# A change to a kernel

A Trainium2 kernel in raw Bass for eight cores. Each change is traced through the code before it is run; then its result is given, and at the end why.

## The inputs

From the reference program:

~~~python
D_MODEL = 1024
BATCH = 32
SEQ = 256
DEPTH = 2
DEC_BATCH = 4
DEC_SEQ = 1024
GRID_W = 64
W_MIX = D_MODEL
W_RET = 3 * D_MODEL // 8
H_RET = 6
DK_RET = W_RET // H_RET
DV_RET = W_RET // H_RET
W_SSD = 3 * D_MODEL // 8
P_SSD = 64
H_SSD = W_SSD // P_SSD
N_SSD = 128
G_SSD = 2
SSD_CONV = 4
CONV_CH = W_SSD + 2 * G_SSD * N_SSD
W_LRU = W_MIX - W_RET - W_SSD
LRU_BLOCKS = 4
LRU_BW = W_LRU // LRU_BLOCKS
LRU_CONV = 4
LRU_C = 8.0
D_FF = ((8 * D_MODEL // 3 + 127) // 128) * 128
FFN_CONV = 3
CHUNK = 64
ROPE_BASE = 10000.0
EPS = 1e-6
IN_DIM = 4 * W_RET + W_SSD + CONV_CH + H_SSD + 2 * W_LRU
F32 = jnp.float32
def setup_inputs(seed: int = 0) -> dict:
    key = jax.random.key(seed)
    ks = jax.random.split(key, 40)
    nrm = lambda k, shape, s: jax.random.normal(k, shape, F32) * s
    gain = lambda k, shape: 1.0 + nrm(k, shape, 0.02)
    g0 = 1.0 - 2.0 ** (-5.0 - jnp.arange(H_RET, dtype=F32))
    ret_base = jnp.log(g0) - jnp.log1p(-g0)
    dt0 = jnp.exp(jax.random.uniform(ks[16], (DEPTH, 2, H_SSD), F32, math.log(1e-3), math.log(1e-1)))
    u0 = jax.random.uniform(ks[26], (DEPTH, 2, W_LRU), F32, 0.9, 0.999)
    a0 = u0 ** (1.0 / LRU_C)
    return {
        "x_prompt": nrm(ks[0], (BATCH, SEQ, D_MODEL), 1.0),
        "x_sample": nrm(ks[1], (DEC_BATCH, DEC_SEQ, D_MODEL), 1.0),
        "c": nrm(ks[2], (DEC_BATCH, D_MODEL), 1.0),
        "c_ctx": nrm(ks[3], (D_MODEL,), 1.0),
        "state_ret": nrm(ks[4], (DEC_BATCH, DEPTH, 2, H_RET, DK_RET, DV_RET), 1.0),
        "state_ssd": nrm(ks[5], (DEC_BATCH, DEPTH, 2, H_SSD, N_SSD, P_SSD), 0.1),
        "state_lru": nrm(ks[6], (DEC_BATCH, DEPTH, 2, W_LRU), 0.5),
        "w_ada": nrm(ks[7], (DEPTH, D_MODEL, 6 * D_MODEL), 0.5 * D_MODEL ** -0.5),
        "b_ada": nrm(ks[8], (DEPTH, 6 * D_MODEL), 0.01),
        "norm1_g": gain(ks[9], (DEPTH, D_MODEL)),
        "norm2_g": gain(ks[10], (DEPTH, D_MODEL)),
        "w_in": nrm(ks[11], (DEPTH, D_MODEL, IN_DIM), D_MODEL ** -0.5),
        "ret_decay": ret_base + nrm(ks[12], (DEPTH, 2, H_RET), 0.1),
        "ret_norm_g": gain(ks[13], (DEPTH, W_RET)),
        "ssd_conv_w": nrm(ks[14], (DEPTH, SSD_CONV, CONV_CH), SSD_CONV ** -0.5),
        "ssd_conv_b": nrm(ks[15], (DEPTH, CONV_CH), 0.01),
        "ssd_dt_bias": dt0 + jnp.log(-jnp.expm1(-dt0)),
        "ssd_a_log": jnp.log(jax.random.uniform(ks[17], (DEPTH, 2, H_SSD), F32, 1.0, 16.0)),
        "ssd_d": gain(ks[18], (DEPTH, H_SSD)),
        "ssd_norm_g": gain(ks[19], (DEPTH, W_SSD)),
        "lru_conv_w": nrm(ks[20], (DEPTH, LRU_CONV, W_LRU), LRU_CONV ** -0.5),
        "lru_conv_b": nrm(ks[21], (DEPTH, W_LRU), 0.01),
        "lru_w_a": nrm(ks[22], (DEPTH, 2, LRU_BLOCKS, LRU_BW, LRU_BW), LRU_BW ** -0.5),
        "lru_b_a": nrm(ks[23], (DEPTH, 2, W_LRU), 0.01),
        "lru_w_x": nrm(ks[24], (DEPTH, 2, LRU_BLOCKS, LRU_BW, LRU_BW), LRU_BW ** -0.5),
        "lru_b_x": nrm(ks[25], (DEPTH, 2, W_LRU), 0.01),
        "lru_lambda": jnp.log(a0) - jnp.log1p(-a0),
        "w_out": nrm(ks[27], (DEPTH, W_MIX, D_MODEL), W_MIX ** -0.5),
        "ffn_w_up": nrm(ks[28], (DEPTH, D_MODEL, 2 * D_FF), D_MODEL ** -0.5),
        "ffn_conv_w": nrm(ks[29], (DEPTH, FFN_CONV, 2 * D_FF), FFN_CONV ** -0.5),
        "ffn_conv_b": nrm(ks[30], (DEPTH, 2 * D_FF), 0.01),
        "ffn_w_down": nrm(ks[31], (DEPTH, D_FF, D_MODEL), D_FF ** -0.5),
        "final_norm_g": gain(ks[32], (D_MODEL,)),
    }
~~~

## The kernel

This version passes the check below. Parts that the changes do not touch are left out, as marked.

~~~python
import numpy as np
from contextlib import ExitStack
import concourse.bass as bass
import concourse.mybir as mybir
from concourse.bass_utils import run_bass_kernel_spmd
F32 = mybir.dt.float32
BF16 = mybir.dt.bfloat16
AF = mybir.ActivationFunctionType
ALU = mybir.AluOpType
AX = mybir.AxisListType
D = 1024
L = 2
NSEG = 6
SEGT = 256
T = NSEG * SEGT
# ... lines 16 to 20 left out
W_LRU = 256
# ... lines 22 to 27 stand in the diff
PK_FCW, PK_FCB, PK_RDEC, PK_DTB, PK_ALOG, PK_SSDD = 128, 260, 304, 322, 334, 346
NPK = 352
CT_P, CT_N, CT_I, CT_E, NCT = 0, 384, 768, 1280, 1284
def piece_list():
    pl = []
    for i in range(12):
        pl.append((("ada", i), "w_ada", i * 512, 512, D))
    for pi, nm in enumerate(("q", "k", "v", "g")):
# ... lines 36 to 41 left out
    for fc in range(8):
# ... lines 43 to 47 left out
    for fc in range(8):
# ... lines 49 to 52 left out
    for (name, srcn, col0, ncols, K) in piece_list():
# ... lines 54 to 65 left out
    def tick(self, name, *key, by=1):
        sem = self.sem(name)
        self.count[name] += by
        assert (name, key) not in self.value, (name, key)
        self.value[name, key] = self.count[name]
        return sem, by
# ... lines 72 to 74 left out
    def at(self, name, *key):
        return self.sem(name), (self.known[name, key] if self.known else 1)
# ... lines 77 to 79 left out
    def wait_ge(self, sem, value):
        if value > self.met.get(id(sem), 0):
            self.met[id(sem)] = value
            self.e.wait_ge(sem, value)
class Arena:
    def __init__(self, nc, base=16512, limit=229344):
        self.nc, self.base, self.top, self.limit, self.n, self.peak = nc, base, base, limit, 0, base
    def alloc(self, name, shape, dt):
        nbytes = int(np.prod(shape[1:])) * (4 if dt == F32 else 2)
        off = (self.top + 31) // 32 * 32
        assert off + nbytes <= self.limit, f"SBUF overflow allocating {name}: {off + nbytes}"
        self.top = off + nbytes
        self.peak = max(self.peak, self.top)
        self.n += 1
        return self.nc.alloc_sbuf_tensor_at(f"{name}_{self.n}", list(shape), dt, offset=off)
    def mark(self):
        return self.top
    def release(self, m):
        self.top = m
def bc(ap, shape):
    return ap.to_broadcast(list(shape))
class Obj:
    pass
def emit(known):
    nc = bass.Bass("TRN2", target_bir_lowering=False)
    din = lambda name, shape: nc.dram_tensor(name, list(shape), F32, kind="ExternalInput").ap()
    dout = lambda name, shape: nc.dram_tensor(name, list(shape), F32, kind="ExternalOutput").ap()
    xT_d = din("xT", [D, T])
# ... lines 108 to 117 left out
    ctab_d = din("ctab", [128, NCT])
    POFF, WTOT = piece_offsets()
    wpk_d = din("wpk", [L, 128, WTOT])
# ... lines 121 to 124 left out
    with ExitStack() as st:
        M = Marks(nc, st, known)
        at, tick = M.at, M.tick
        AR = Arena(nc)
        pd = [st.enter_context(nc.psum_tensor(f"psd{i}", [128, 1024], F32)) for i in range(4)]
        ps = [pd[i // 2][:, (i % 2) * 512:(i % 2 + 1) * 512] for i in range(8)]
        xT = AR.alloc("xT", [128, 8, T], F32)
# ... lines 132 to 144 stand in the diff
        rmask = AR.alloc("rmask", [128, 6, 384], F32)
# ... lines 146 to 151 left out
        epsT = AR.alloc("epsT", [128, 1], F32)
        quarter = AR.alloc("quarter", [128, 1], F32)
# ... lines 154 to 159 stand in the diff
        top = AR.mark()
# ... lines 161 to 163 left out
        def layout(nseg):
# ... lines 165 to 190 left out
            proj = AR.mark()
# ... lines 192 to 227 left out
            proj = AR.mark()
# ... lines 229 to 242 left out
            AR.release(top)
            Z.Sbf = AR.alloc("Sbfs", [128, nch, 2, 384], BF16)
            B.ssd = Z
# ... lines 246 to 281 stand in the diff
        def stage_end(q, e, me, *k):
            if me != "sp":
                e.drain().then_inc(*tick(f"end_{me}", *k))
            for other in ("pe", "act", "dve", "pool"):
                if other != me:
                    q.wait_ge(*at(f"end_{other}", *k))
            for o in OUTS if k[-1] in ("retscan", "ssdscan", "lru") else ():
                if me == "sp":
                    M.note(o, "end", *k)
                q.wait_ge(*at(o, "end", *k))
# ... lines 292 to 296 left out
        def sp_ret(q, e, l, g, R, seg0, nseg):
            ntok = nseg * SEGT
            if g == 0:
                for d in range(2):
                    e.dma_start(out=R.S0[:, d, :], in_=s0ret_d[l, d]).then_inc(*tick("ld_s0", l, g, "ret", d, by=16))
                for i in range(2):
                    e.dma_start(out=R.rope[i][:], in_=rope_d[i, seg0 * SEGT:seg0 * SEGT + ntok, :].rearrange("(c p) f -> p c f", p=128)).then_inc(*tick("ld_rope", l, i, by=16))
            for n in range(nseg):
                q.wait_ge(*(at("dve_rS", l, n) if g == 0 else at("act_kv", l, g, n)))
                for d in range(2):
                    s = n if d == 0 or g == 1 else nseg - 1 - n
# ... lines 308 to 330 stand in the diff
                sp_ret(q, e, l, g, B.ret, seg0, nseg)
                stage_end(q, e, "sp", l, g, "retscan")
                q.wait_ge(*at("dve_lst", l, g))
                e.dma_start(out=olru_d[l, :, seg0:seg0 + nseg, :], in_=B.lru.lst[:]).then_inc(*tick("out_lru", l, g, by=16))
                stage_end(q, e, "sp", l, g, "lru")
                for d in range(2):
                    e.dma_start(out=B.ssd.S0[:, d, :], in_=s0ssd_d[l, d]).then_inc(*tick("ld_s0", l, g, "ssd", d, by=16))
                stage_end(q, e, "sp", l, g, "ssdproj")
                for n in range(1, nch, 2):
                    q.wait_ge(*at("dve_S", l, g, n, "new"))
                    for d in range(2):
# ... lines 342 to 348 stand in the diff
                    q.wait_ge(*at("dve_yo", tb, kc))
                    e.dma_start(out=yT_d[kc * 128:(kc + 1) * 128, tb * 512:(tb + 1) * 512], in_=yo[:, kc % 2, :]).then_inc(*tick(f"yout{kc % 2}", tb, kc, by=16))
            q.wait_ge(*at("yout0", 2, 6))
# ... lines 352 to 358 stand in the diff
                for kc in range(8):
                    q.wait_ge(*at("act_sq", *k, tb, kc))
                    if kc == 0 and tb > 0:
                        q.wait_ge(*at("act_rstd", *k, tb - 1))
                    ins = e.matmul(out=ps[1][:, :], lhsT=onesb[:], rhs=sq[:, kc, :], start=(kc == 0), stop=(kc == 7))
                    ins.then_inc(*tick("pe_sumsq", *k, tb, kc))
        def pe_ret(q, e, l, g, R, hT, nseg):
# ... lines 366 to 375 left out
            for pi, nm in enumerate(("q", "k", "v")):
                wv, wi = pe_piece(q, l, g, (nm,))
                for c in range(nch):
# ... lines 379 to 382 left out
                    for kc in range(8):
                        ins = e.matmul(out=ps[i % 5][:, 0:384], lhsT=chunk(hT, kc, c), rhs=wv[:, kc, :], start=(kc == 0), stop=(kc == 7))
                    ins.then_inc(*tick("pe_rp", *K, i))
# ... lines 386 to 391 stand in the diff
            for n in range(nseg):
                kv = pd[n % 2]
# ... lines 394 to 396 left out
                for fc in range(3):
                    f = slice(fc * 128, (fc + 1) * 128)
                    for jb in range(2):
                        c = 2 * n + jb
                        ins = e.matmul(out=kv[:, fc * 256:(fc + 1) * 256], lhsT=R.Ktok[:, c, f], rhs=R.Vs[:, c % 4, :, f], start=(jb == 0), stop=(jb == 1))
                ins.then_inc(*tick("pe_rkv", *K, n))
            for i in range(3 * ntb):
                fc, tb = divmod(i, ntb)
                if i >= 3:
                    q.wait_ge(*at("act_rg", *K, i - 3))
                for kc in range(8):
                    ins = e.matmul(out=ps[4 + i % 3].rearrange("p (a b) -> p a b", a=2), lhsT=wv[:, kc, fc * 128:(fc + 1) * 128], rhs=hT[:, kc, 2 * tb:2 * tb + 2, 1:257], start=(kc == 0), stop=(kc == 7))
# ... lines 409 to 421 left out
            def variance(y):
# ... lines 423 to 425 left out
                e.matmul(out=ps[5], lhsT=blk64[:], rhs=R.sq[y % 2][:], start=True, stop=True).then_inc(*tick("pe_rvar", *K, y))
            scores(0)
            for x in range(12 * ntb):
                tb, fc, s2, hp = x // 12, x // 4 % 3, x // 2 % 2, x % 2
                y, s = x // 4, 2 * tb + s2
# ... lines 431 to 436 stand in the diff
                for jb in range(2):
# ... lines 438 to 448 left out
        def pe_lru(q, e, l, g, U, hT, nseg):
            ntb = nseg // 2
            K = (l, g)
            wv, wi = pe_piece(q, l, g, ("lru",))
# ... lines 453 to 479 left out
        def pe_ssdproj(q, e, l, g, Z, hT, nseg):
            nch, ntb = nseg * 2, nseg // 2
            K = (l, g)
            wv, wi = pe_piece(q, l, g, ("dt",))
# ... lines 484 to 488 left out
            wv, wi = pe_piece(q, l, g, ("z",))
# ... lines 490 to 512 left out
            for x in range(7 * ntb):
                fc, p = divmod(x, ntb)
                if fc % 4 == 0 and p == 0:
                    wv, wi = pe_piece(q, l, g, ("xbc", fc // 4))
# ... lines 517 to 530 left out
        def pe_ssdscan(q, e, l, g, Z, nch):
# ... lines 532 to 562 left out
            for c in range(nch):
# ... lines 564 to 576 left out
                for h in range(6):
# ... lines 578 to 580 left out
                    ins = e.matmul(out=ps[3 + c % 2][:, oc], lhsT=ssdDI[:, h, :], rhs=Z.XS[:, c, oc], start=False, stop=True)
                ins.then_inc(*tick("pe_so", *K, c))
# ... lines 583 to 588 stand in the diff
            q.wait_ge(*at("ld_pool", "onesb"))
# ... lines 590 to 604 stand in the diff
                pe_ret(q, e, l, g, B.ret, hT, nseg)
                stage_end(q, e, "pe", l, g, "retscan")
                pe_lru(q, e, l, g, B.lru, hT, nseg)
                stage_end(q, e, "pe", l, g, "lru")
# ... lines 609 to 612 left out
                for fc in range(8):
                    wv, wi = pe_piece(q, l, g, ("out", fc))
                    for tb in range(ntb):
                        i = fc * ntb + tb
                        if i >= 5:
                            q.wait_ge(*at("dve_res1", l, g, i - 5))
# ... lines 619 to 627 stand in the diff
                    for j in range(4 if pi < 5 else 2):
                        for p in range(ntb):
                            for vg, (wv, wi) in enumerate(wvs):
# ... lines 631 to 639 left out
                for fc in range(8):
                    wv, wi = pe_piece(q, l, g, ("dn", fc))
# ... lines 642 to 655 left out
        def act_norm(q, e, k, bufs3, ntb, seg0, hT, Ax, sh0):
            sq, rstd, tmpx = bufs3 if len(bufs3) == 3 else (*bufs3, None)
            for tb in range(ntb):
                t0 = (seg0 + 2 * tb) * SEGT
                for kc in range(8):
                    if tb > 0:
                        q.wait_ge(*at("pe_sumsq", *k, tb - 1, kc))
                    e.activation(out=sq[:, kc, :], in_=xT[:, kc, t0:t0 + 512], func=AF.Square).then_inc(*tick("act_sq", *k, tb, kc))
                q.wait_ge(*at("pe_sumsq", *k, tb, 7))
                if tb > 0:
                    q.wait_ge(*at("dve_tmpx" if hT is not None else "dve_yo", *((*k, tb - 1, 7) if hT is not None else (tb - 1, 7))))
                e.activation(out=rstd[:], in_=ps[1][:, :], func=AF.Ln, scale=1.0 / D, bias=epsT[:]).then_inc(*tick("act_lnms", *k, tb))
                q.wait_ge(*at("act_lnms", *k, tb))
# ... lines 669 to 675 stand in the diff
            if l > 0:
# ... lines 677 to 680 left out
            q.wait_ge(*at("ld_tab", l))
# ... lines 682 to 684 left out
            e.activation(out=rcd[:].rearrange("p a b -> p (a b)"), in_=retla[:, l, 12:18], func=AF.Exp, scale=256.0).then_inc(*tick("act_tab", l, "dec"))
            q.wait_ge(*at("dve_tab", l, 5))
# ... lines 687 to 818 left out
        def act_ssdscan(q, e, l, g, Z, nch, seg0):
# ... lines 820 to 842 left out
            for c in range(nch):
# ... lines 844 to 859 left out
                e.activation(out=Z.un[c % 2][:], in_=u, func=AF.Copy, scale=Z.ss[:, 0:1]).then_inc(*tick("act_un", *K, c))
            out(nch - 1)
        def act_program(e):
            q = Lane(e)
            q.wait_ge(*at("ld_c", "cT", 7))
            e.activation(out=scT[:], in_=cTf[:], func=AF.Silu).then_inc(*tick("act_scT"))
            e.activation(out=tmp12[:], in_=pk[:, :, PK_RDEC:PK_RDEC + 18], func=AF.Exp, scale=-1.0).then_inc(*tick("act_set", 0))
            q.wait_ge(*at("act_set", 0))
            e.activation(out=tmp12[:], in_=tmp12[:], func=AF.Ln, bias=1.0).then_inc(*tick("act_set", "ret"))
            e.activation(out=ssdA[:], in_=pk[:, :, PK_ALOG:PK_ALOG + 12], func=AF.Exp).then_inc(*tick("act_set", "ssd"))
            e.activation(out=tmp4[:], in_=pk[:, :, PK_LLAM:PK_LLAM + 4], func=AF.Exp, scale=-1.0).then_inc(*tick("act_set", 1))
# ... lines 871 to 885 stand in the diff
                stage_end(q, e, "act", l, g, "retscan")
                act_lru(q, e, l, g, B.lru, nseg)
                stage_end(q, e, "act", l, g, "lru")
                act_ssdproj(q, e, l, g, B.ssd, nseg)
# ... lines 890 to 897 stand in the diff
                        for vg in range(2):
# ... lines 899 to 904 left out
                            e.activation(out=ua[:], in_=pair(pd[u % 3])[:, :, 1:257], func=AF.Identity, scale=pk[:, l, wc:wc + 1], bias=pk[:, l, wb:wb + 1]).then_inc(*tick("act_utap", l, g, u))
# ... lines 906 to 910 left out
        def dve_norm(q, e, k, bufs3, ntb, seg0):
            for tb in range(ntb):
                t0 = (seg0 + 2 * tb) * SEGT
                q.wait_ge(*at("act_rstd", *k, tb))
# ... lines 915 to 925 stand in the diff
                q.wait_ge(*at("dve_tab", l, "p", h))
                e.scalar_tensor_tensor(out=rmask[:, h, :], in0=bufs[0].ctab[:, CT_N:CT_N + 384], scalar=retla[:, l, 6 + h:7 + h], in1=rmask[:, h, :], op0=ALU.mult, op1=ALU.add).then_inc(*tick("dve_tab", l, h))
# ... lines 928 to 940 stand in the diff
# ... lines 941 to 1008 left out
            for x in range(12 * ntb):
# ... lines 1010 to 1013 left out
                e.tensor_tensor(out=R.A[x % 3][:], in0=ps[x % 3].rearrange("p (a b) -> p a b", a=2), in1=bass.AP(rmask, h * 384 + 128, [[6 * 384, 128], [-128, 2], [1, 256]]), op=ALU.mult).then_inc(*tick("dve_rA", *K, x))
# ... lines 1015 to 1020 stand in the diff
            e.tensor_tensor(out=h[:, :, 1:nseg, 0], in0=h[:, :, 0:nseg - 1, 256], in1=bc(lk8, [128, 8, nseg - 1]), op=ALU.mult)
            for r in range(right):
                ins = e.tensor_tensor(out=h[:, :, 0:nseg - 1, 257 + r], in0=h[:, :, 1:nseg, 1 + r], in1=bc(lk8, [128, 8, nseg - 1]), op=ALU.mult)
# ... lines 1024 to 1102 left out
        def dve_ssdscan(q, e, l, g, Z, seg0, nseg):
# ... lines 1104 to 1136 left out
            for c in range(nch):
# ... lines 1138 to 1144 left out
                e.tensor_tensor(out=t[:, 0, :], in0=ps[3 + c % 2][:, 0:384], in1=t[:, 0, :], op=ALU.add).then_inc(*tick("dve_st", *K, c, 1))
                q.wait_ge(*at("dve_st", *K, c, 1))
                e.tensor_tensor(out=t[:, 0, :], in0=t[:, 0, :], in1=t[:, 1, :], op=ALU.add).then_inc(*tick("dve_st", *K, c, 2))
# ... lines 1148 to 1151 left out
        def dve_residual(q, e, l, g, seg0, ntb, prod, done, bank, col0):
            for fc in range(8):
                for tb in range(ntb):
# ... lines 1155 to 1161 stand in the diff
            e.memset(ap=blk64[0:64, 0:64], constant=1.0 / 64)
# ... lines 1163 to 1170 left out
            q.wait_ge(*at("act_set", "lru"))
# ... lines 1172 to 1193 stand in the diff
                dve_norm(q, e, (l, g, 1), B.n1, ntb, seg0)
                dve_halo(q, e, B.hT, l, g, seg0, nseg, 2, "dve_halo1", at("act_h", l, g, 1, ntb - 1, 7))
# ... lines 1196 to 1199 left out
                stage_end(q, e, "dve", l, g, "lru")
                dve_ssdproj(q, e, l, g, B.ssd, seg0, nseg)
                stage_end(q, e, "dve", l, g, "ssdproj")
# ... lines 1203 to 1209 stand in the diff
                dve_halo(q, e, B.h2T, l, g, seg0, nseg, 1, "dve_halo2", at("act_h", l, g, 2, ntb - 1, 7))
# ... lines 1211 to 1214 left out
                for fc in range(22):
                    for p in range(ntb):
                        i = fc * ntb + p
                        for vg in range(2):
# ... lines 1219 to 1224 left out
                            e.scalar_tensor_tensor(out=ua[:], in0=u3[:, :, 2:258], scalar=pk[:, l, wc + 2:wc + 3], in1=ua[:], op0=ALU.mult, op1=ALU.add).then_inc(*tick("dve_up", l, g, u))
# ... lines 1226 to 1230 left out
            rstd = fin[1]
            for tb in range(3):
                q.wait_ge(*at("act_rstd", "f", 0, 0, tb))
                for kc in range(8):
# ... lines 1235 to 1240 stand in the diff
            e.memset(ap=R.KTp[:], constant=0.0)
            e.memset(ap=R.Vp[:], constant=0.0)
# ... lines 1243 to 1249 stand in the diff
                if c >= 4:
                    q.wait_ge(*at("pe_rkv", *K, c // 2 - 2))
# ... lines 1252 to 1257 stand in the diff
                for s in range(nseg):
                    if s >= 2:
                        q.wait_ge(*at("pe_rin", l, 12 * ((s - 2) // 2) + 4 * 2 + 2 * (s % 2) + 1))
# ... lines 1261 to 1266 stand in the diff
            q.wait_ge(*at("dve_dte", *K))
# ... lines 1268 to 1285 left out
        def pool_program(e):
            q = Lane(e)
            for l in range(L):
                for j in range(8):
# ... lines 1290 to 1304 stand in the diff
                load_upto(q, e, l, g, ("z",))
                stage_end(q, e, "pool", l, g, "lru")
                load_upto(q, e, l, g, ("out", 1))
                stage_end(q, e, "pool", l, g, "ssdproj")
# ... lines 1309 to 1319 stand in the diff
            block.scalar(act_program)
# ... lines 1321 to 1369 left out
def prep_inputs(inp):
# ... lines 1371 to 1374 left out
    for l in range(L):
        for (name, srcn, col0, ncols, K) in piece_list():
            o, nk, _ = offs[name]
# ... lines 1378 to 1380 left out
    pk = np.zeros((L, 128, NPK), np.float32)
# ... lines 1382 to 1389 left out
        for fc in range(7):
# ... lines 1391 to 1393 left out
        for fc in range(2):
# ... lines 1395 to 1401 left out
        for fc in range(44):
# ... lines 1403 to 1469 left out
    B, SQ = 32, 256
# ... lines 1471 to 1489 left out
~~~

## The check

Each version is built for the chip and then run in the instruction-level simulator with its race detector on. The run must end, and the outputs must be finite and agree with the reference within bounds. A version can fail by a data race, a semaphore race, a deadlock, NaN or inf, wrong values, a read of memory that it has not written, or a refusal by the build. The simulator fills memory that was never written with NaN and refuses most reads of bytes that still belong to an earlier tile.

## Change 1, to the kernel above

~~~diff
--- before.py
+++ after.py
@@ -22,6 +22,7 @@
 D_FF = 2816
 IN_DIM = 3334
 EPS = 1e-6
+EXTRA = 204768
 GROUPS = ((0, 4), (4, 2))
 PK_N1, PK_N2, PK_BADA, PK_RNG, PK_SNG = 0, 8, 16, 64, 67
 PK_SCW, PK_SCB, PK_LCW, PK_LCB, PK_LBA, PK_LBX, PK_LLAM = 70, 98, 105, 113, 115, 119, 123
@@ -132,13 +133,13 @@
         pk = AR.alloc("pk", [128, L, NPK], F32)
         pkf = AR.alloc("pkf", [128, 8], F32)
         flags = AR.alloc("flags", [128, 32], F32)
-        cmat = AR.alloc("cmat", [128, 6, 128], F32)
+        cmat = AR.alloc("cmat", [128, 5, 128], F32)
         identb = AR.alloc("identb", [128, 128], BF16)
         onesb = AR.alloc("onesb", [128, 128], BF16)
         scT = AR.alloc("scT", [128, 8, 2], BF16)
-        modT = AR.alloc("modT", [128, 48, 2], F32)
-        A1 = AR.alloc("A1", [128, 8, 2], F32)
-        A2 = AR.alloc("A2", [128, 8, 2], F32)
+        modT = AR.alloc("modT", [128, L, 48, 2], F32)
+        A1 = AR.alloc("A1", [128, L, 8, 2], F32)
+        A2 = AR.alloc("A2", [128, L, 8, 2], F32)
         lruw = AR.alloc("lruw", [128, L * 8, 128], BF16)
         ssdDI = AR.alloc("ssdDI", [128, 6, 128], BF16)
         retla = AR.alloc("retla", [128, L, 18], F32)
@@ -154,6 +155,10 @@
         lruh = AR.alloc("lruh", [128, L, 12], F32)
         NSLOT = 3
         wbuf = [AR.alloc(f"wbuf{i}", [128, 4096], BF16) for i in range(NSLOT)]
+        here = AR.mark()
+        AR.release(EXTRA)
+        wbuf += [AR.alloc(f"wbuf{NSLOT + i}", [128, 4096], BF16) for i in range(3)]
+        AR.release(here)
         TRI = [cmat[:, 0, :], cmat[:, 1, :]]
         STRICT = [cmat[:, 2, :], cmat[:, 3, :]]
         ONESF = cmat[:, 4, :]
@@ -246,36 +251,57 @@
             AR.release(top)
             B.h2T = AR.alloc("h2T", [128, 8, nseg, 258], BF16)
             B.actT = AR.alloc("actT", [128, 22, ntok], BF16)
-            B.n2 = (AR.alloc("sq", [128, 8, 512], BF16), AR.alloc("rstd", [128, 512], F32), AR.alloc("tmpx", [128, 4, 512], F32))
+            proj = AR.mark()
+            B.n2 = (AR.alloc("sq", [128, 8, 512], BF16), AR.alloc("rstd2", [128, nseg // 2, 512], F32), AR.alloc("tmpx", [128, 4, 512], F32))
+            AR.release(proj)
             B.uacc = [AR.alloc(f"uacc{i}", [128, 2, 256], F32) for i in range(8)]
             return B
         bufs = [layout(nseg) for (_, nseg) in GROUPS]
         AR.release(top)
         fin = (AR.alloc("sq", [128, 8, 512], BF16), AR.alloc("rstd", [128, 512], F32))
         yo = AR.alloc("yo", [128, 2, 512], F32)
-        order = []
+        ADA = {(0, 0): dict(q=(4,), k=(5,), v=(6, 7), s=(8, 9, 10, 11)), (0, 1): dict(q=(0,), k=(1,), v=(2, 3), s=(4, 5)),
+               (1, 0): dict(q=(6,), k=(7,), v=(8, 9), s=(10, 11)), (1, 1): dict(q=(), k=(), v=(), s=())}
+        order = [(0, 0, ("ada", i)) for i in range(4)]
         for l in range(L):
-            order += [(l, 0, ("ada", i)) for i in range(12)]
             for g in range(2):
-                order += [(l, g, (n,)) for n in ("q", "k", "v", "g", "lru", "dt", "z")]
+                la = 1 if (l, g) == (0, 1) else l
+                for n in ("q", "k", "v", "g"):
+                    order += [(l, g, (n,))] + [(la, 0, ("ada", i)) for i in ADA[l, g].get(n, ())]
+                order += [(la, 0, ("ada", i)) for i in ADA[l, g]["s"]]
+                order += [(l, g, (n,)) for n in ("lru", "dt", "z")]
                 order += [(l, g, ("xbc", 0)), (l, g, ("xbc", 1))]
                 order += [(l, g, ("out", fc)) for fc in range(8)]
                 for pi in range(6):
                     order += [(l, g, ("upv", pi)), (l, g, ("upg", pi))]
                 order += [(l, g, ("dn", fc)) for fc in range(8)]
         place = {k: i for i, k in enumerate(order)}
+        slot_of, before = [], []
+        free = {s: -1 for s in range(6)}
+        for i, (l, g, name) in enumerate(order):
+            wide = place[l, 0, ("out", 2)] <= i < (place[1, 0, ("q",)] if l == 0 else len(order))
+            s = min((s for s in free if wide or s < NSLOT), key=lambda s: free[s])
+            slot_of.append(s)
+            before.append(free[s])
+            free[s] = i
         USER = dict(ada="pe_ada", q="pe_rp", k="pe_rp", v="pe_rp", g="pe_rp", z="pe_sz", dt="pe_sdt", xbc="pe_sx",
                     lru="pe_lg", out="pe_out", upv="pe_up", upg="pe_up", dn="pe_dn")
         def wview(i):
             _, nk, ncols = POFF[order[i][2]]
-            return bass.AP(wbuf[i % NSLOT], 0, [[4096, 128], [ncols, nk], [1, ncols]])
+            return bass.AP(wbuf[slot_of[i]], 0, [[4096, 128], [ncols, nk], [1, ncols]])
         def load_upto(q, e, l, g, name):
             for i in range(load_upto.n, place[l, g, name] + 1):
-                if i >= NSLOT:
-                    q.wait_ge(*at(USER[order[i - NSLOT][2][0]], "piece", i - NSLOT))
                 pl, _, pname = order[i]
+                s, j = slot_of[i], before[i]
+                if j >= 0:
+                    q.wait_ge(*at(USER[order[j][2][0]], "piece", j))
+                if s >= NSLOT and (j < 0 or j < place[pl, 0, ("out", 0)]):
+                    for other in ("pe", "act", "dve"):
+                        q.wait_ge(*at(f"end_{other}", pl, 0, "ssdscan"))
+                    for o in OUTS:
+                        q.wait_ge(*at(o, "end", pl, 0, "ssdscan"))
                 off, nk, ncols = POFF[pname]
-                e.dma_start(out=wbuf[i % NSLOT][:, 0:nk * ncols], in_=wpk_d[pl][:, off:off + nk * ncols]).then_inc(*tick(f"w{i % NSLOT}", i, by=16))
+                e.dma_start(out=wbuf[s][:, 0:nk * ncols], in_=wpk_d[pl][:, off:off + nk * ncols]).then_inc(*tick(f"w{s}", i, by=16))
             load_upto.n = max(load_upto.n, place[l, g, name] + 1)
         load_upto.n = 0
         OUTS = ["out_S0", "out_S1", "out_S2", "out_lru", "out_ret"]
@@ -308,23 +334,24 @@
                     e.dma_start(out=oret_d[seg0 + s, l, d], in_=R.KVs[:, s, d, :]).then_inc(*tick("out_ret", l, g, n, d, by=16))
         def sp_program(e):
             q = Lane(e)
-            for kc in range(8):
-                e.dma_start(out=xT[:, kc, :], in_=xT_d[kc * 128:(kc + 1) * 128, :]).then_inc(*tick("ld_x", kc, by=16))
             for l in range(L):
                 e.dma_start(out=pk[:, l, :], in_=pk_d[l]).then_inc(*tick("ld_c", "pk", l, by=16))
                 e.dma_start(out=s0lru[:, l, :], in_=s0lru_d[l]).then_inc(*tick("ld_c", "s0", l, by=16))
             e.dma_start(out=pkf[:], in_=pkf_d).then_inc(*tick("ld_c", "pkf", by=16))
             e.dma_start(out=flags[:], in_=flags_d).then_inc(*tick("ld_c", "flags", by=16))
-            for j in range(6):
+            for j in range(5):
                 e.dma_start(out=cmat[:, j, :], in_=cmat_d[j]).then_inc(*tick("ld_c", "cmat", j, by=16))
             for kc in range(8):
                 e.dma_start(out=cTf[:, kc, :], in_=cT_d[kc * 128:(kc + 1) * 128, :]).then_inc(*tick("ld_c", "cT", kc, by=16))
+            e.dma_start(out=bufs[0].ctab[:], in_=ctab_d).then_inc(*tick("ld_tab", 0, by=16))
+            for g, ts_ in ((0, slice(0, 1024)), (1, slice(1024, 1536))):
+                for kc in range(8):
+                    e.dma_start(out=xT[:, kc, ts_], in_=xT_d[kc * 128:(kc + 1) * 128, ts_]).then_inc(*tick(f"ld_x{g}", kc, by=16))
             stage_end(q, e, "sp", "setup")
-            q.wait_ge(*at("ld_x", 7))
             for l, g, seg0, nseg in both:
                 B, nch = bufs[g], nseg * 2
                 gt0, ntok = seg0 * SEGT, nseg * SEGT
-                if g == 0:
+                if g == 0 and l > 0:
                     e.dma_start(out=B.ctab[:], in_=ctab_d).then_inc(*tick("ld_tab", l, by=16))
                 stage_end(q, e, "sp", l, g, "start")
                 stage_end(q, e, "sp", l, g, "norm1")
@@ -342,7 +369,6 @@
                         c = n if d == 0 else nch - 1 - n
                         e.dma_start(out=ossd_d[seg0 + c // 2, l, d], in_=B.ssd.S[(n + 1) % 3][:, d, :]).then_inc(*tick(f"out_S{(n + 1) % 3}", l, g, n, d, by=16))
                 stage_end(q, e, "sp", l, g, "ssdscan")
-                stage_end(q, e, "sp", l, g, "outproj")
                 stage_end(q, e, "sp", l, g, "ffn")
             for tb in range(3):
                 for kc in range(8):
@@ -352,7 +378,7 @@
             q.wait_ge(*at("yout1", 2, 7))
         def pe_piece(q, l, g, name):
             i = place[l, g, name]
-            q.wait_ge(*at(f"w{i % NSLOT}", i))
+            q.wait_ge(*at(f"w{slot_of[i]}", i))
             return wview(i), i
         def pe_norm(q, e, k, sq, ntb):
             for tb in range(ntb):
@@ -386,6 +412,8 @@
                     if 2 <= i < 2 * nch + 2:
                         turn(i - 2)
                 M.note("pe_rp", "piece", wi)
+                for piece in ADA[l, g][nm]:
+                    pe_ada(q, e, 1 if (l, g) == (0, 1) else l, piece)
             wv, wi = pe_piece(q, l, g, ("g",))
             q.wait_ge(*at("dve_vc", *K, nch - 1))
             q.wait_ge(*at("act_rT", *K, 2 * nch - 1))
@@ -431,6 +459,9 @@
                 oc = ps[3 + y % 2][:, s2 * 256:(s2 + 1) * 256]
                 if x + 1 < 12 * ntb:
                     scores(x + 1)
+                late = ADA[l, g]["s"]
+                if x % 5 == 4 and x // 5 < len(late):
+                    pe_ada(q, e, 1 if (l, g) == (0, 1) else l, late[x // 5])
                 q.wait_ge(*at("dve_rA", *K, x))
                 if x % 4 == 0 and y >= 2:
                     q.wait_ge(*at("dve_ryt", *K, y - 2))
@@ -583,6 +614,16 @@
                 if c > 0:
                     turn(c - 1)
             turn(nch - 1)
+        def pe_ada(q, e, l, piece):
+            wv, wi = pe_piece(q, l, 0, ("ada", piece))
+            for j4 in range(4):
+                fc = piece * 4 + j4
+                for kc in range(8):
+                    ins = e.matmul(out=ps[7][:, fc * 2:fc * 2 + 2], lhsT=wv[:, kc, j4 * 128:(j4 + 1) * 128], rhs=scT[:, kc, :], start=(kc == 0), stop=(kc == 7))
+            ins.then_inc(*tick("pe_ada", "piece", wi))
+        def pe_square(q, e, l, g, i, ntb, sq):
+            q.wait_ge(*at("act_sq2", l, g, i))
+            e.matmul(out=ps[6 + i % ntb], lhsT=onesb[:], rhs=sq[:, i % 8, :], start=(i // ntb == 0), stop=(i // ntb == 7)).then_inc(*tick("pe_sumsq2", l, g, i))
         def pe_program(e):
             q = Lane(e)
             stage_end(q, e, "pe", "setup")
@@ -590,15 +631,10 @@
             for l, g, seg0, nseg in both:
                 B, nch, ntb = bufs[g], nseg * 2, nseg // 2
                 hT = B.hT
-                if g == 0:
+                if l == 0 and g == 0:
                     q.wait_ge(*at("act_scT"))
-                    for piece in range(12):
-                        wv, wi = pe_piece(q, l, 0, ("ada", piece))
-                        for j4 in range(4):
-                            fc = piece * 4 + j4
-                            for kc in range(8):
-                                ins = e.matmul(out=ps[0][:, fc * 2:fc * 2 + 2], lhsT=wv[:, kc, j4 * 128:(j4 + 1) * 128], rhs=scT[:, kc, :], start=(kc == 0), stop=(kc == 7))
-                        ins.then_inc(*tick("pe_ada", "piece", wi))
+                    for piece in range(4):
+                        pe_ada(q, e, 0, piece)
                 stage_end(q, e, "pe", l, g, "start")
                 pe_norm(q, e, (l, g, 1), B.n1[0], ntb)
                 stage_end(q, e, "pe", l, g, "norm1")
@@ -619,9 +655,11 @@
                         for kc in range(8):
                             ins = e.matmul(out=ps[1 + i % 5][:, :], lhsT=wv[:, kc, :], rhs=B.ycT[:, kc, tb * 512:(tb + 1) * 512], start=(kc == 0), stop=(kc == 7))
                         ins.then_inc(*tick("pe_out", l, g, i))
+                        if i >= 3:
+                            pe_square(q, e, l, g, i - 3, ntb, B.n2[0])
                     M.note("pe_out", "piece", wi)
-                stage_end(q, e, "pe", l, g, "outproj")
-                pe_norm(q, e, (l, g, 2), B.n2[0], ntb)
+                for i in range(8 * ntb - 3, 8 * ntb):
+                    pe_square(q, e, l, g, i, ntb, B.n2[0])
                 q.wait_ge(*at("dve_halo2", l, g))
                 for pi in range(6):
                     wvs = [pe_piece(q, l, g, (nm, pi)) for nm in ("upv", "upg")]
@@ -669,7 +707,26 @@
                 e.activation(out=rstd[:], in_=rstd[:], func=AF.Exp, scale=-0.5).then_inc(*tick("act_rstd", *k, tb))
                 for kc in range(8 if hT is not None else 0):
                     q.wait_ge(*at("dve_tmpx", *k, tb, kc))
-                    e.activation(out=hT(kc, tb), in_=tmpx[:, kc % 4, :].rearrange("p (a b) -> p a b", a=2), func=AF.Identity, scale=Ax[:, kc, k[1]:k[1] + 1], bias=modT[:, sh0 + kc, k[1]:k[1] + 1]).then_inc(*tick("act_h", *k, tb, kc))
+                    e.activation(out=hT(kc, tb), in_=tmpx[:, kc % 4, :].rearrange("p (a b) -> p a b", a=2), func=AF.Identity, scale=Ax[:, k[0], kc, k[1]:k[1] + 1], bias=modT[:, k[0], sh0 + kc, k[1]:k[1] + 1]).then_inc(*tick("act_h", *k, tb, kc))
+        def act_norm2(q, e, l, g, B, ntb, seg0):
+            sq, rstd, tmpx = B.n2
+            for i in range(8 * ntb):
+                fc, tb = divmod(i, ntb)
+                t0 = (seg0 + 2 * tb) * SEGT
+                q.wait_ge(*at("dve_res1", l, g, i))
+                if i >= 8:
+                    q.wait_ge(*at("pe_sumsq2", l, g, i - 8))
+                e.activation(out=sq[:, i % 8, :], in_=xT[:, fc, t0:t0 + 512], func=AF.Square).then_inc(*tick("act_sq2", l, g, i))
+            for tb in range(ntb):
+                q.wait_ge(*at("pe_sumsq2", l, g, 7 * ntb + tb))
+                e.activation(out=rstd[:, tb, :], in_=ps[6 + tb], func=AF.Ln, scale=1.0 / D, bias=epsT[:]).then_inc(*tick("act_lnms", l, g, 2, tb))
+            for tb in range(ntb):
+                q.wait_ge(*at("act_lnms", l, g, 2, tb))
+                e.activation(out=rstd[:, tb, :], in_=rstd[:, tb, :], func=AF.Exp, scale=-0.5).then_inc(*tick("act_rstd", l, g, 2, tb))
+            for tb in range(ntb):
+                for kc in range(8):
+                    q.wait_ge(*at("dve_tmpx", l, g, 2, tb, kc))
+                    e.activation(out=B.h2T[:, kc, 2 * tb:2 * tb + 2, 1:257], in_=tmpx[:, kc % 4, :].rearrange("p (a b) -> p a b", a=2), func=AF.Identity, scale=A2[:, l, kc, g:g + 1], bias=modT[:, l, 24 + kc, g:g + 1]).then_inc(*tick("act_h", l, g, 2, tb, kc))
         def B_ycT(g):
             return bufs[g].ycT
         def act_tables(q, e, l):
@@ -871,15 +928,15 @@
             q.wait_ge(*at("act_set", 1))
             e.activation(out=tmp4[:], in_=tmp4[:], func=AF.Ln, bias=1.0).then_inc(*tick("act_set", "lru"))
             stage_end(q, e, "act", "setup")
-            q.wait_ge(*at("ld_x", 7))
             q.wait_ge(*at("dve_eps"))
             for l, g, seg0, nseg in both:
                 B, nch, ntb, ntok = bufs[g], nseg * 2, nseg // 2, nseg * SEGT
                 if g == 0:
                     act_tables(q, e, l)
                 stage_end(q, e, "act", l, g, "start")
+                q.wait_ge(*at(f"ld_x{g}", 7))
                 if g == 0:
-                    q.wait_ge(*at("dve_mod", l))
+                    q.wait_ge(*at("dve_mod", l, 8))
                 act_norm(q, e, (l, g, 1), B.n1, ntb, seg0, lambda kc, tb: B.hT[:, kc, 2 * tb:2 * tb + 2, 1:257], A1, 0)
                 stage_end(q, e, "act", l, g, "norm1")
                 act_ret(q, e, l, g, B.ret, nseg)
@@ -890,8 +947,7 @@
                 stage_end(q, e, "act", l, g, "ssdproj")
                 act_ssdscan(q, e, l, g, B.ssd, nch, seg0)
                 stage_end(q, e, "act", l, g, "ssdscan")
-                stage_end(q, e, "act", l, g, "outproj")
-                act_norm(q, e, (l, g, 2), B.n2, ntb, seg0, lambda kc, tb: B.h2T[:, kc, 2 * tb:2 * tb + 2, 1:257], A2, 24)
+                act_norm2(q, e, l, g, B, ntb, seg0)
                 for fc in range(22):
                     for p in range(ntb):
                         i = fc * ntb + p
@@ -915,11 +971,22 @@
                 for kc in range(8):
                     if kc >= 4 or tb > 0:
                         q.wait_ge(*at("act_h", *k, *((tb, kc - 4) if kc >= 4 else (tb - 1, kc + 4))))
-                    e.tensor_tensor(out=bufs3[2][:, kc % 4, :], in0=xT[:, kc, t0:t0 + 512], in1=bufs3[1][:], op=ALU.mult).then_inc(*tick("dve_tmpx", *k, tb, kc))
+                    e.tensor_tensor(out=bufs3[2][:, kc % 4, :], in0=xT[:, kc, t0:t0 + 512], in1=bufs3[1][:] if k[2] == 1 else bufs3[1][:, tb, :], op=ALU.mult).then_inc(*tick("dve_tmpx", *k, tb, kc))
+        def dve_mod(q, e, l, p0, p1):
+            c = slice(p0 * 4, p1 * 4)
+            q.wait_ge(*at("pe_ada", "piece", place[l, 0, ("ada", p1 - 1)]))
+            e.tensor_tensor(out=modT[:, l, c, :], in0=ps[7][:, p0 * 8:p1 * 8].rearrange("p (a b) -> p a b", b=2), in1=bc(pk[:, l, PK_BADA + p0 * 4:PK_BADA + p1 * 4].unsqueeze(2), [128, (p1 - p0) * 4, 2]), op=ALU.add).then_inc(*tick("dve_ada", l, p0))
+            q.wait_ge(*at("dve_ada", l, p0))
+            for Ax, sc0, ng in ((A1, 8, PK_N1), (A2, 32, PK_N2)):
+                if p0 * 4 < sc0 + 8 <= p1 * 4:
+                    e.tensor_scalar(out=Ax[:, l], in0=modT[:, l, sc0:sc0 + 8, :], scalar1=1.0, scalar2=None, op0=ALU.add).then_inc(*tick("dve_ada", l, "s", sc0))
+                    q.wait_ge(*at("dve_ada", l, "s", sc0))
+                    e.tensor_tensor(out=Ax[:, l], in0=Ax[:, l], in1=bc(pk[:, l, ng:ng + 8].unsqueeze(2), [128, 8, 2]), op=ALU.mult).then_inc(*tick("dve_mod", l, sc0))
         def dve_tables(q, e, l):
             if l > 0:
                 q.wait_ge(*at("pool_Vs", l - 1, 1, 3))
             q.wait_ge(*at("dve_setup"))
+            q.wait_ge(*at("ld_pool", "onesb"))
             q.wait_ge(*at("ld_tab", l))
             for h in range(6):
                 e.tensor_scalar(out=rmask[:, h, :], in0=bufs[0].ctab[:, CT_P:CT_P + 384], scalar1=retla[:, l, h:h + 1], scalar2=None, op0=ALU.mult).then_inc(*tick("dve_tab", l, "p", h))
@@ -928,13 +995,13 @@
             if l > 0:
                 q.wait_ge(*at("pe_so", l - 1, 1, 3))
             for h in range(6):
-                e.tensor_scalar(out=ssdDI[:, h, :], in0=cmat[:, 5, :], scalar1=pk[:, l, PK_SSDD + h:PK_SSDD + h + 1], scalar2=None, op0=ALU.mult)
+                e.tensor_scalar(out=ssdDI[:, h, :], in0=identb[:], scalar1=pk[:, l, PK_SSDD + h:PK_SSDD + h + 1], scalar2=None, op0=ALU.mult)
             for d in range(2):
                 for jb in range(2):
                     ins = e.tensor_scalar(out=rend[:, d, jb, :], in0=retla[:, l, d * 6:(d + 1) * 6], scalar1=bufs[0].ctab[:, CT_E + d * 2 + jb:CT_E + d * 2 + jb + 1], scalar2=None, op0=ALU.mult)
             ins.then_inc(*tick("dve_tab", l, "end"))
             q.wait_ge(*at("act_tab", l, "mask"))
-            e.tensor_tensor(out=rmask[:, :, 128:256], in0=rmask[:, :, 128:256], in1=bc(cmat[:, 5, :].unsqueeze(1), [128, 6, 128]), op=ALU.add).then_inc(*tick("dve_tab", l, "mask"))
+            e.tensor_tensor(out=rmask[:, :, 128:256], in0=rmask[:, :, 128:256], in1=bc(identb[:].unsqueeze(1), [128, 6, 128]), op=ALU.add).then_inc(*tick("dve_tab", l, "mask"))
         def dve_ret(q, e, l, g, B, seg0, nseg):
             R = B.ret
             nch, ntb = nseg * 2, nseg // 2
@@ -1015,6 +1082,12 @@
                 if x % 4 == 3 and x > 3:
                     normed(x // 4 - 1)
             normed(3 * ntb - 1)
+            if (l, g) == (0, 0):
+                dve_mod(q, e, 0, 4, 12)
+            elif (l, g) == (0, 1):
+                dve_mod(q, e, 1, 0, 6)
+            elif (l, g) == (1, 0):
+                dve_mod(q, e, 1, 6, 12)
         def dve_halo(q, e, h, l, g, seg0, nseg, right, name, done):
             lk8 = flags[:, seg0 + 1:seg0 + nseg].unsqueeze(1)
             q.wait_ge(*done)
@@ -1155,7 +1228,7 @@
                     i = fc * ntb + tb
                     q.wait_ge(*at(prod, l, g, i))
                     ts_ = slice((seg0 + 2 * tb) * SEGT, (seg0 + 2 * tb + 2) * SEGT)
-                    e.scalar_tensor_tensor(out=xT[:, fc, ts_], in0=bank(i)[:, :], scalar=modT[:, col0 + fc, g:g + 1], in1=xT[:, fc, ts_], op0=ALU.mult, op1=ALU.add).then_inc(*tick(done, l, g, i))
+                    e.scalar_tensor_tensor(out=xT[:, fc, ts_], in0=bank(i)[:, :], scalar=modT[:, l, col0 + fc, g:g + 1], in1=xT[:, fc, ts_], op0=ALU.mult, op1=ALU.add).then_inc(*tick(done, l, g, i))
         def dve_program(e):
             q = Lane(e)
             e.memset(ap=epsT[:], constant=EPS)
@@ -1172,22 +1245,13 @@
             e.tensor_scalar_mul(out=lruh[:, :, 8:12], in0=tmp4[:], scalar1=-4.0)
             e.tensor_scalar_mul(out=lruh[:, :, 0:8], in0=pk[:, :, PK_LBA:PK_LBA + 8], scalar1=0.5).then_inc(*tick("dve_setup"))
             stage_end(q, e, "dve", "setup")
-            q.wait_ge(*at("ld_x", 7))
             q.wait_ge(*at("ld_c", "cT", 7))
             for l, g, seg0, nseg in both:
                 B, nch, ntb, ntok = bufs[g], nseg * 2, nseg // 2, nseg * SEGT
                 if g == 0:
                     dve_tables(q, e, l)
-                    q.wait_ge(*at("pe_ada", "piece", place[l, 0, ("ada", 11)]))
-                    psv = ps[0][:, 0:96].rearrange("p (a b) -> p a b", a=48)
-                    e.tensor_tensor(out=modT[:], in0=psv, in1=bc(pk[:, l, PK_BADA:PK_BADA + 48].unsqueeze(2), [128, 48, 2]), op=ALU.add).then_inc(*tick("dve_ada", l, 0))
-                    q.wait_ge(*at("dve_ada", l, 0))
-                    for Ax, sc0 in ((A1, 8), (A2, 32)):
-                        e.tensor_scalar(out=Ax[:], in0=modT[:, sc0:sc0 + 8, :], scalar1=1.0, scalar2=None, op0=ALU.add).then_inc(*tick("dve_ada", l, sc0))
-                    q.wait_ge(*at("dve_ada", l, 32))
-                    for Ax, ng in ((A1, PK_N1), (A2, PK_N2)):
-                        ins = e.tensor_tensor(out=Ax[:], in0=Ax[:], in1=bc(pk[:, l, ng:ng + 8].unsqueeze(2), [128, 8, 2]), op=ALU.mult)
-                    ins.then_inc(*tick("dve_mod", l))
+                if l == 0 and g == 0:
+                    dve_mod(q, e, 0, 0, 4)
                 stage_end(q, e, "dve", l, g, "start")
                 for edge, s in ((0, 0), (257, nseg - 1), (258, nseg - 1)):
                     e.memset(ap=B.hT[:, :, s, edge:edge + 1], constant=0.0)
@@ -1203,7 +1267,6 @@
                 dve_ssdscan(q, e, l, g, B.ssd, seg0, nseg)
                 stage_end(q, e, "dve", l, g, "ssdscan")
                 dve_residual(q, e, l, g, seg0, ntb, "pe_out", "dve_res1", lambda i: ps[1 + i % 5], 16)
-                stage_end(q, e, "dve", l, g, "outproj")
                 for edge in (0, 257):
                     e.memset(ap=B.h2T[:, :, 0 if edge == 0 else nseg - 1, edge:edge + 1], constant=0.0)
                 dve_norm(q, e, (l, g, 2), B.n2, ntb, seg0)
@@ -1235,6 +1298,9 @@
                     if kc >= 2 or tb > 0:
                         q.wait_ge(*at(f"yout{kc % 2}", *((tb, kc - 2) if kc >= 2 else (tb - 1, kc + 6))))
                     e.scalar_tensor_tensor(out=yo[:, kc % 2, :], in0=xT[:, kc, tb * 512:(tb + 1) * 512], scalar=pkf[:, kc:kc + 1], in1=rstd[:], op0=ALU.mult, op1=ALU.mult).then_inc(*tick("dve_yo", tb, kc))
+        def load_late(q, e, l, g, n):
+            for i in ADA[l, g]["s"][0:n]:
+                load_upto(q, e, 1 if (l, g) == (0, 1) else l, 0, ("ada", i))
         def pool_ret(q, e, l, g, R, nseg):
             nch = nseg * 2
             K = (l, g)
@@ -1243,7 +1309,7 @@
             if g == 0:
                 e.memset(ap=R.Sbf[:], constant=0.0)
             e.drain().then_inc(*tick("pool_zero", *K))
-            load_upto(q, e, l, g, ("lru",))
+            load_upto(q, e, l, g, ("v",))
             q.wait_ge(*at("act_tab", l, "end"))
             for c in range(nch):
                 q.wait_ge(*at("act_rp", *K, 2 * nch + c))
@@ -1252,6 +1318,7 @@
                 for d in range(2):
                     ins = e.tensor_tensor(out=R.Vs[:, c % 4, d, :].rearrange("p (a b) -> p a b", a=6), in0=R.Vtok[:, c, :].rearrange("p (a b) -> p a b", a=6), in1=bc(rend[:, d, c % 2, :].unsqueeze(2), [128, 6, 64]), op=ALU.mult)
                 ins.then_inc(*tick("pool_Vs", *K, c))
+            load_upto(q, e, l, g, ("g",))
             if g == 0:
                 q.wait_ge(*at("act_rT", *K, 2 * nch - 1))
                 q.wait_ge(*at("act_tab", l, "dec"))
@@ -1261,6 +1328,9 @@
                     for d in range(2):
                         ins = e.tensor_tensor(out=R.Qs[s % 2][:, d, :, :], in0=R.QT[:, :, s * 256:(s + 1) * 256], in1=rdec[:, d, :, :], op=ALU.mult)
                     ins.then_inc(*tick("pool_Qs", l, s))
+                    if s == 1:
+                        load_late(q, e, l, g, 2)
+            load_late(q, e, l, g, 4)
         def pool_ssdscan(q, e, l, g, Z, nch):
             K = (l, g)
             six = lambda a: a.rearrange("p (a b) -> p a b", a=6)
@@ -1290,15 +1360,13 @@
                     e.dma_start(out=lruw[:, l * 8 + j, :], in_=lruw_d[l, j]).then_inc(*tick("ld_pool", "lruw", l, j, by=16))
             e.dma_start(out=identb[:], in_=cmat_d[5]).then_inc(*tick("ld_pool", "identb", by=16))
             e.dma_start(out=onesb[:], in_=cmat_d[4]).then_inc(*tick("ld_pool", "onesb", by=16))
-            load_upto(q, e, 0, 0, ("ada", 2))
+            load_upto(q, e, 0, 0, ("ada", 3))
             stage_end(q, e, "pool", "setup")
             q.wait_ge(*at("ld_c", "cT", 7))
             for l, g, seg0, nseg in both:
                 B, nch = bufs[g], nseg * 2
-                if g == 0:
-                    load_upto(q, e, l, g, ("ada", 11))
                 stage_end(q, e, "pool", l, g, "start")
-                load_upto(q, e, l, g, ("v",))
+                load_upto(q, e, l, g, ("k",))
                 stage_end(q, e, "pool", l, g, "norm1")
                 pool_ret(q, e, l, g, B.ret, nseg)
                 stage_end(q, e, "pool", l, g, "retscan")
@@ -1309,11 +1377,7 @@
                 pool_ssdscan(q, e, l, g, B.ssd, nch)
                 stage_end(q, e, "pool", l, g, "ssdscan")
                 load_upto(q, e, l, g, ("out", 7))
-                stage_end(q, e, "pool", l, g, "outproj")
-                load_upto(q, e, l, g, ("upg", 0))
                 load_upto(q, e, l, g, ("dn", 7))
-                if l + 1 < L and g == 1:
-                    load_upto(q, e, l + 1, 0, ("ada", 1))
                 stage_end(q, e, "pool", l, g, "ffn")
         with nc.Block() as block:
             block.tensor(pe_program)
~~~

### Trace

1. Hunks in order.
 - Constant `EXTRA = 204768`.
 - `cmat` shrinks to 5 matrices. `modT`, `A1` and `A2` gain an L axis. Three `wbuf` slots are placed at `EXTRA`.
 - `n2` gets a per-tb `rstd2`, and `uacc` overlays `n2`.
 - `ADA` spreads the ada pieces through `order`. `slot_of`/`before` replace `i % NSLOT`, and `load_upto` is rewritten.
 - SP: `ctab` moves before the setup stage end, `ld_x` splits into `ld_x0`/`ld_x1`, and the outproj stage end goes.
 - PE: `pe_ada` writes ps[7] and is called from `pe_ret`. `pe_square` writes ps[6 + tb] during the output projection.
 - ACT: `act_norm2`, indexed `Ax`/`modT`, and a wait on `ld_x{g}`.
 - DVE: `dve_mod` in column ranges, and `identb` in place of `cmat[:, 5]`.
 - Pool: `load_late`, finer `load_upto` calls, and in setup `("ada", 3)` in place of `("ada", 2)`.

2. Space. `EXTRA` is a multiple of 32, and 204768 + 3 x 8192 = 229344, equal to `limit`, so the assert `<=` holds. Persistent growth is modT +384, A1 +64, A2 +64, cmat -512, so `top` is unchanged.
 Does the group 0 FFN layout reach `EXTRA`? The visible allocations give: 16512 + 49152 (xT) + 2816 + 32 + 128 + 2560 + 512 + 32 + 768 + 256 + 4096 + 1536 + 160 + 9216 + 160 (epsT, quarter, lruh) + 24576 = 112512, plus the hidden allocations of lines 146 to 151. h2T 16512 + actT 45056 + n2 (8192 + 4096 + 8192) = 82048. The end is 194560 plus the hidden part, so 10208 bytes remain for those six lines. Their sizes are left out. The group 1 mixer layouts are left out as well.

3. Slots. `free` starts at -1 for all six slots, and `wide` is false before `place[0, 0, ("out", 2)]`, so early pieces choose among slots 0, 1 and 2 by the smallest `free`.
 - i=0 (ada0): slot 0, before -1.
 - i=1 (ada1): slot 1, before -1.
 - i=2 (ada2): slot 2, before -1.
 - i=3 (ada3): `free` is {0:0, 1:1, 2:2}, so slot 0, before 0.
 - i=4 (q): slot 1, before 1. i=5 (ada4): slot 2, before 2. i=6 (k): slot 0, before 3.
 Layer 1 ada entries inside (0,1) have l = 1, so `wide` compares with `place[1, 0, ("out", 2)]`, is false, and they stay in slots 0 to 2. That is consistent.

4. Does the loader's first call block? Pool setup runs `load_upto(q, e, 0, 0, ("ada", 3))`, so `range(0, 4)`. For i = 0, 1, 2, j = -1 and no wait is issued. For i = 3, j = 0, and
 `q.wait_ge(*at(USER[order[j][2][0]], "piece", j))`
 is a wait on `pe_ada` for piece 0, issued before the DMA of ada3. The next Pool line is `stage_end(q, e, "pool", "setup")`, whose `e.drain().then_inc(*tick("end_pool", ...))` comes after that wait in Pool's program.

5. Who increments `pe_ada`? Only `pe_ada`, by `ins.then_inc(*tick("pe_ada", "piece", wi))`. PE's program begins `stage_end(q, e, "pe", "setup")`. With me = "pe" it drains, increments `end_pe`, then waits on `end_act`, `end_dve` and `end_pool` for "setup". Only afterwards come `q.wait_ge(*at("ld_pool", "onesb"))`, `q.wait_ge(*at("act_scT"))` and `for piece in range(4): pe_ada(q, e, 0, piece)`.
 So PE waits for `end_pool` "setup" before it can issue piece 0, while Pool waits for piece 0 before it can post `end_pool` "setup". The other engines also wait for `end_pool` and cannot supply `pe_ada`.

6. Can anything break the cycle? The wait value is the recorded count after piece 0, at least 1, against an initial 0, and `Lane.wait_ge` drops a wait only when Pool has already met that value on this semaphore, which it has not. Could slot 3 have been picked for i = 3? No: `wide` is false and `s < NSLOT` limits the choice. The previous code stopped at `("ada", 2)`, i = 2, with `if i >= NSLOT` false for all three, and loaded the rest only after the setup stage end. The new bound crosses the three-slot ring by one piece. The cycle stands on every schedule.

7. The rest of the ada ring after setup. `load_upto(("k",))` runs after the "start" stage end and covers q (needs ada1 consumed), ada4 (ada2) and k (ada3). All three are consumed by PE before its own "start" end, so that call would not block.
 `("v",)` covers ada5 (needs q used) and v (needs ada4 used); PE uses q, then ada4, then k, which is consistent.

8. `dve_mod` ranges. (0; 0, 4) fills columns 0 to 15 and ticks `dve_mod` (0, 8), since 0 < 16 <= 16. (0; 4, 12) ticks (0, 32). (1; 0, 6) ticks (1, 8), and (1; 6, 12) ticks (1, 32). The ACT wait `at("dve_mod", l, 8)` therefore has a tick in each layer. Gate columns 16 to 23 are ready before `dve_residual` in both layers.
 ps[7] is read after `pe_ada` of the last piece of the range, and the next writer lies beyond a stage end. Which bank the `turn` transposes in `pe_ret` use is left out.

9. Merged norm 2. With ntb = 2, `pe_square` starts at i = 0, 1 in banks 6 and 7 and stops at i = 14, 15, so the two open groups are in separate banks; the Trainium skill's PSUM page clears written bits only in the bank that a first matmul targets. PE at out-projection step i waits for `act_sq2` i - 3, which needs `dve_res1` i - 3, which needs `pe_out` i - 3, issued earlier. No cycle there. `sq` slot reuse is guarded by `pe_sumsq2` i - 8.
 The removed outproj stage end leaves the h2T edge memsets behind `dve_residual`, whose last wait is the final `pe_out`, so ycT is no longer being read. `uacc` over `n2` is written after `pe_up`, which follows `dve_halo2`, which follows the last `act_h`. Closed.

10. Loads and constants. `ld_x0` index 7 is the full count of 128 over eight DMAs, and ACT waits before its first Square. DVE reads xT only after `act_rstd`. `identb` in `dve_tables` is covered by `ld_pool` "onesb", the final count of that semaphore. `ctab` now lands before the setup end; whether it shares bytes with the setup temporaries is in lines left out.

11. Weighing. The hidden overlaps (ctab with setup temporaries, ps[7] with `turn`, the group 1 layout with `EXTRA`) are possible only, and all but the ctab one lie later in the run. The setup cycle is certain: Pool waits for `pe_ada` piece 0 while PE waits for `end_pool` "setup", and neither has an earlier instruction that releases the other. No printed operand looks refusable by the build on its own account. The forecast is a deadlock in the setup stage, before any matmul has run.

Verdict before the run: it deadlocks (chance of passing: 2 in 100).

### Result

The version deadlocked.

~~~text
DeadlockException: Deadlock detected!
simulate(): machine quiescent with 5 timeline(s) still parked — deadlock:
  Core 0: PL waits for PE, PE waits for PL.
  Core 0: PL is stuck at I-19208 (EventSemaphore, just before kernel.py:304): pe_ada (Sem107) is 0 and must be >= 1. PE I-325 (Matmult, kernel.py:622) would add 1, but comes 35 instructions after I-290, where PE is stuck; 23 more instructions would add to it.
  Core 0: PE is stuck at I-290 (EventSemaphore): end_pool (Sem103) is 0 and must be >= 1. PL I-19210 (Drain, just after kernel.py:304) would add 1, but comes 2 instructions after I-19208, where PL is stuck; 28 more instructions would add to it.
  Core 0: DVE is stuck at I-15045 (EventSemaphore): end_pool (Sem103) is 0 and must be >= 1. PL I-19210 (Drain, just after kernel.py:304) would add 1, but comes 2 instructions after I-19208, where PL is stuck; 28 more instructions would add to it.
  Core 0: ACT is stuck at I-12009 (EventSemaphore): end_pool (Sem103) is 0 and must be >= 1. PL I-19210 (Drain, just after kernel.py:304) would add 1, but comes 2 instructions after I-19208, where PL is stuck; 28 more instructions would add to it.
  Core 0: SP is stuck at I-20005 (EventSemaphore): end_pool (Sem103) is 0 and must be >= 1. PL I-19210 (Drain, just after kernel.py:304) would add 1, but comes 2 instructions after I-19208, where PL is stuck; 28 more instructions would add to it.
~~~

## Trying a fix

Steps 4 to 6 of the trace found this cycle: PL stops at I-19208 on `pe_ada` (Sem107) 0 of 1, PE at I-290 on `end_pool` (Sem103). The same slip recurs in `pool_ret`: at `c` = 4 Pool waits for `pe_rkv`, which PE posts only after pieces that Pool loads behind that loop.

~~~diff
--- before.py
+++ after.py
@@ -1315,4 +1315,5 @@
                 q.wait_ge(*at("act_rp", *K, 2 * nch + c))
                 if c >= 4:
+                    load_upto(q, e, l, g, ("g",))
                     q.wait_ge(*at("pe_rkv", *K, c // 2 - 2))
                 for d in range(2):
@@ -1361,6 +1362,7 @@
             e.dma_start(out=identb[:], in_=cmat_d[5]).then_inc(*tick("ld_pool", "identb", by=16))
             e.dma_start(out=onesb[:], in_=cmat_d[4]).then_inc(*tick("ld_pool", "onesb", by=16))
+            load_upto(q, e, 0, 0, ("ada", 2))
+            stage_end(q, e, "pool", "setup")
             load_upto(q, e, 0, 0, ("ada", 3))
-            stage_end(q, e, "pool", "setup")
             q.wait_ge(*at("ld_c", "cT", 7))
             for l, g, seg0, nseg in both:
~~~

Pool posts `end_pool` first, then loads piece 3 before the "start" stage end, so PE can reach it. In group 0 the pieces up to `g` load before the first `pe_rkv` wait; they need only `k`, `ada` 5 and `v` consumed, which likely needs no `Vs`. After the loop the call remains for group 1. The risks left are overlaps in left-out lines: `ctab` with setup temporaries, `ycT` with the new `sq`, bank 7 with `turn`, and the slots at `EXTRA`. Chance of passing: 77 in 100.

The patched version passed the check.

The pass confirms that the second hunk, the one in `pool_program`, ends the setup cycle and that the run completes; the patched version was not run on a chip. The patch cures the fault. The second hunk was not run without the first, the one in `pool_ret`, so the need for the first rests on the code. In group 0 the first hunk holds back no `Vs`: from `c` = 4 on the loop waits for `pe_rkv`, which PE posts only after it has used `v`. The load could also stand before that loop. "`ada` 5" is true of layer 0; in layer 1 it is `ada` 7. "likely needs no `Vs`" was a guess at left-out lines.

## Why change 1 failed

The deciding rule comes from the code's own waits: no engine may wait for an increment whose producer stands behind an increment that the waiting engine posts only later. Before the change the setup bound used each of the three slots once, so it asked for no consumer, and in `pool_ret` the weights up to `("lru",)` were requested ahead of the `Vs` loop. A chip would hang too, since the Trainium skill's page on debugging hangs lists unsatisfiable semaphore waits as a cause.

The trace in hindsight. The forecast was right. Steps 4 and 5 decided it, and the message confirms both waits. The sums of step 2 (112512, 82048, 194560, 10208) and the slots of step 3 recount correctly.

Step 7 stopped early. It followed the loads as far as `("v",)` and did not set the later call for `("g",)` against the `Vs` loop. In group 0, with nch = 8, PE needs two ada pieces and g before its first `pe_rkv`, so the code has a second cycle there. The failing run stopped before it, and the patched version has the mend, so no run showed this cycle.

Step 10 says that `ctab` lands before the setup end. SP only issues that load there, and its `stage_end` does not wait for it; the waits on `ld_tab` in `act_tables` and `dve_tables` are what show that it has landed.

Steps 2, 8 and 10 left layout and `turn` banks open on unprinted lines. The patched version passed with those parts unchanged, so the check found no fault in them there.

To carry over. When a change raises the bound of a preload placed before an all-engine stage end, count the pieces against the ring's slots: the first reused slot waits for a consumer that may itself stand behind that stage end. Then repeat the count for each later loader call against the point where the consumer first needs the piece.
